# A change to a kernel

A Trainium2 kernel in Tile. Each change is traced through the code before it is run; then its result is given, and at the end why.

## The inputs

From the reference program:

~~~python
D_MODEL = 1024
BATCH = 1
SEQ = 256
DEPTH = 2
N_BRANCH = 4
HEAD_DIM = 64
BRANCH_WIDTH = D_MODEL // N_BRANCH
N_HEADS = BRANCH_WIDTH // HEAD_DIM
NORM_EPS = 1e-6
RW_DECAY_LORA = 64
RW_AAA_LORA = 64
RW_GATE_LORA = 128
RW_DECAY_SCALE = 0.606531
RW_LN_EPS = 64e-5
SB_BLOCK = 128
RET_CHUNK = 128
RET_GN_EPS = 1e-5
ROPE_BASE = 10000.0
CONV_WIDTH = 31
CONV_LN_EPS = 1e-5
D_FF = 2816
N_EXPERTS = 8
TOP_K = 2
D_FF_EXPERT = 1408
MOE_BLOCK = 256
RW_IN = 3 * BRANCH_WIDTH + RW_DECAY_LORA + RW_AAA_LORA + RW_GATE_LORA
SB_IN = 3 * BRANCH_WIDTH
RET_IN = 4 * BRANCH_WIDTH
CONV_IN = 2 * BRANCH_WIDTH
N_IN = RW_IN + SB_IN + RET_IN + CONV_IN
MIX_SPLITS = [RW_IN, RW_IN + SB_IN, RW_IN + SB_IN + RET_IN]
RW_SPLITS = [BRANCH_WIDTH, 2 * BRANCH_WIDTH, 3 * BRANCH_WIDTH,
             3 * BRANCH_WIDTH + RW_DECAY_LORA, 3 * BRANCH_WIDTH + RW_DECAY_LORA + RW_AAA_LORA]
DEPTH_2 = 1
N_HEADS_2 = 8
N_KV_GROUPS = 2
GROUP_SIZE = N_HEADS_2 // N_KV_GROUPS
CMP_STRIDE = 16
def setup_inputs(seed=0):
    out = dict(first_inputs(seed))
    for name, value in second_inputs(seed + 1).items():
        if name != "x":
            out[name + "_2"] = value
    return out
def setup_inputs(seed=0):
    import zlib
    import numpy as np
    out = dict(_drawn_inputs(seed))
    spreads = {}
    factors = {'rw_w2': 3.013,
     'rw_k_k': 15.136,
     'rw_ln_b': 8.0,
     'sb_q_norm': 3.072,
     'sb_k_norm': 2.737,
     'conv_b': 7.087,
     'conv_ln_b': 8.0,
     'q_norm_gain_2': 8.0,
     'k_norm_gain_2': 8.0,
     'cmp_b1_2': 8.0,
     'lru_ba_2': 64.0,
     'lru_bx_2': 45.236,
     'rel_bias_2': 5.845}
    for name, (base, spread) in spreads.items():
        noise = np.random.default_rng([zlib.crc32(name.encode()), seed]).standard_normal(out[name].shape)
        drawn = base * np.exp(spread * noise) if base else spread * noise
        out[name] = __import__('jax').numpy.asarray(drawn.astype(out[name].dtype))
    for name, factor in factors.items():
        out[name] = (out[name] * factor).astype(out[name].dtype)
    return out
~~~

## The kernel

This version passes the check below. Parts that the changes do not touch are left out, as marked.

~~~python
import math
from contextlib import ExitStack
import numpy as np
import concourse.bass as bass
import concourse.tile as tile
from concourse import mybir
F32 = mybir.dt.float32
F32R = mybir.dt.float32r
I32 = mybir.dt.int32
AF = mybir.ActivationFunctionType
OP = mybir.AluOpType
AX = mybir.AxisListType
PSUM = bass.MemoryType.PSUM
DRAM = bass.MemoryType.DRAM
P = 128
T = 256
# ... lines 17 to 19 left out
D = 1024
KC = 8
NEG = -1e30
_C = {}
def _constants():
# ... lines 25 to 27 left out
    same = (s // 64) == (t // 64)
# ... lines 29 to 31 left out
    mix = {}
# ... lines 33 to 38 left out
    mix["id64"] = (np.arange(P)[:, None] % 64 == np.arange(64)[None, :]).astype(f)
    mix["ntri"] = np.where(s >= t, -1.0, 0.0).astype(f)
    mix["lt"] = lt
    mix["neg"] = np.where(s < t, 0.0, NEG).astype(f)
    perm = np.zeros((P, P), f)
    perm[np.arange(P), (np.arange(P) // 64) * 64 + (d + 32) % 64] = 1.0
    mix["perm"] = perm
    inv = (10000.0 ** (-np.arange(0, 64, 2, dtype=np.float64) / 64)).astype(f)
    ang = (tt[None, :].astype(f) * inv[d % 32][:, None]).astype(np.float64)
    mix["cos"] = np.cos(ang).astype(f)
    mix["sin"] = (np.sin(ang) * np.where(d < 32, -1.0, 1.0)[:, None]).astype(f)
    mix["le"] = (s <= t).astype(f)
    lg = np.log(1.0 - 2.0 ** (-5.0 - np.arange(4)))
    pos = np.arange(2)[None, :, None] * P + np.arange(P)[:, None, None]
    mix["gs"] = (np.exp(-pos * lg) * 0.125).reshape(P, 8)
    mix["gt"] = np.exp(pos * lg).reshape(P, 8)
    ident = {"ident": (s == t), "bones": same}
    moe = {"mlt": lt, "iota": np.broadcast_to(np.arange(P, dtype=f), (P, P)),
           "io8": np.broadcast_to(np.tile(np.arange(8, dtype=f) - 8.0, 2), (P, 16)),
           "mfold": np.arange(P)[:, None] % 32 == np.arange(16)[None, :], "col8": np.broadcast_to(np.arange(32) == 8, (P, 32))}
    cm = np.zeros((P, 2, 16))
    for j in range(2):
        for c in range(15):
            cm[:, j, c] = (128 * j + np.arange(P) - (16 * c + 31)) >= 0
    nsa = {"cmask": cm.reshape(P, 32), "fold": np.arange(P)[:, None] % 32 == np.arange(32)[None, :]}
    res = {}
    for g, blocks in (("c_id", ident), ("c_mix", mix), ("c_moe", moe), ("c_nsa", nsa)):
        o = 0
        for k, v in blocks.items():
            _C[k] = (g, o, v.shape[1])
            o += v.shape[1]
        res[g] = np.ascontiguousarray(np.concatenate([np.asarray(v, f) for v in blocks.values()], axis=1))
    dist = 255 - np.arange(384)
    n = np.maximum(dist, 0)
    nf = np.maximum(n, 1).astype(f)
    large = 16 + (np.log(nf / f(16)) / f(math.log(128 / 16)) * f(16)).astype(np.int32)
    large = np.minimum(large, 31)
    bucket = np.where(n < 16, n, large)
    line = np.zeros((33, 384), f)
# ... lines 78 to 85 left out
def build(tc, I, out, dbg=None, upto=99):
    nc = tc.nc
    V, S, G = nc.vector, nc.scalar, nc.gpsimd
    dma = nc.sync.dma_start
    es = ExitStack()
    nosync = mybir.DependencyInfo(mybir.DependencyClass.NoSync, mybir.DependencyReason.DATA)
    def dump(name, ap):
        if dbg is not None and name in dbg:
            nc.gpsimd.dma_start(out=dbg[name], in_=ap)
    cp = es.enter_context(tc.tile_pool(name="cp", bufs=1))
    wp = es.enter_context(tc.tile_pool(name="wp", bufs=4))
    pp = es.enter_context(tc.tile_pool(name="pp", bufs=4, space=PSUM))
    dp = es.enter_context(tc.tile_pool(name="dp", bufs=1, space=DRAM))
    rec = [None]
    class Recorded:
        def __getattr__(self, name):
            def call(*a, **k):
                i = getattr(nc.tensor, name)(*a, **k)
                if rec[0] is not None:
                    rec[0].append(i)
                return i
            return call
    TE = Recorded()
    def behind_fill(chain, fill, places):
        for c, f in places:
# ... lines 111 to 116 stand in the diff
        if chain:
            k = id(b)
            if k in last_in and last_in[k][0] is b:
                tc.add_manual_dep(i.ins, last_in[k][1].ins.name, nosync, reason="bank order")
            last_in[k] = (b, i)
        return i
    ap_ = es.enter_context(tc.tile_pool(name="acts", bufs=1))
    ctile = {}
    late = {}
    def cload(g, pool, eng):
        ctile[g] = pool.tile(list(_CONST[g].shape), F32, name=g)
        eng.dma_start(out=ctile[g], in_=I[g])
    def C(k):
        g, o, n = _C[k]
        return ctile[g][:, o:o + n]
# ... lines 132 to 137 left out
    def loaded_rows(pool, items, name, eng, hold=lambda i: i):
        n = sum(r for _, _, r in items)
        rows = pool.tile([P, P], F32, name=name + "r", tag=name + "r", bufs=1)
# ... lines 141 to 152 left out
    def turned_columns(loaded, hold=lambda i: i):
        rows, n, where, name = loaded
# ... lines 155 to 157 left out
        hold(V.tensor_copy(out=cols[:, 0], in_=ps[:, :n]))
# ... lines 159 to 165 left out
        S.copy(out=hi, in_=src)
        V.tensor_sub(out=lo, in0=src, in1=hi)
    def wsplit(raw, k, n, perm=False):
        with tc.high_priority(offset=HP[0]):
            return wsplit_(raw, k, n, perm)
    HP = [0, 0]
    more = {"pool": None, "raw": 0, "split": 0, "few": 0, "lead": 0}
    turn = {"raw": 0, "split": 0}
    lead = {"n": 0, "ops": (), "hold": (), "late": None}
    behind = []
    def slot(kind, shapes):
# ... lines 177 to 180 left out
        at = min(more["lead"], own)
        if t_ < at or t_ >= at + 3:
            t_ -= 3 * (t_ >= at)
            return [more["pool"].tile(sh, dt, name=nm, tag=f"{nm}x{t_}", bufs=1) for nm, sh, dt in shapes]
        return [wp.tile(sh, dt, name=nm, tag=nm, bufs=3) for nm, sh, dt in shapes]
    def spare(pool, raw, split_, lead=0):
        more.update(pool=pool, raw=raw, split=split_, few=0, lead=lead)
        turn.update(raw=0, split=0)
    def wsplit_(raw, k, n, perm):
# ... lines 190 to 200 left out
        else:
            a = S.copy(out=h, in_=raw)
            i = V.tensor_sub(out=o, in0=raw, in1=h)
            if lead["n"]:
                lead["n"] -= 1
                if lead["late"] and not lead["n"]:
                    tc.add_manual_dep(i.ins, lead["late"].ins.name, nosync, reason="choice first")
                for x, y in zip((a, i), lead["ops"]):
                    tc.add_manual_dep(x.ins, y.ins.name, nosync, reason="activations first")
                for r in lead["hold"]:
                    tc.add_manual_dep(r.ins, i.ins.name, nosync, reason="first half first")
                lead["hold"] = ()
            if behind:
                tc.add_manual_dep(i.ins, behind.pop().ins.name, nosync, reason="norm first")
        return h, o
    def wload(src, k, n, rows=False, pinned=False):
        with tc.high_priority(offset=HP[1]):
            return wload_(src, k, n, rows, pinned)
    def wload_(src, k, n, rows, pinned):
        raw, = slot("raw", [("raw", [P, 2048], F32)])
# ... lines 221 to 235 left out
    def wstream(W, c0, cn, K, perm=False, rows=False, raw=None, pre=None):
# ... lines 237 to 241 left out
        for k0 in range(0, K, per):
            kn = min(per, K - k0)
            rs = slice(k0 * P, (k0 + kn) * P)
            src = [W[rs, a:a + w] for a, w in c0] if isinstance(c0, list) else W[rs, c0:c0 + cn]
            raw = pre.pop(0) if pre else wload(src, kn, cn, rows)
# ... lines 247 to 250 left out
                yield k0 + k1, ks, h, o
    def dense(W, c0, cn, K, act, jobs, perm=False, rows=False, raw=None, pre=None):
        kth = lambda a, kc: a[kc // 2][:, kc % 2] if isinstance(a, list) else a[:, kc]
        res, regions = [], []
        cur, used = None, 512
# ... lines 256 to 262 stand in the diff
                used += T
            else:
# ... lines 265 to 271 stand in the diff
                    used += n
                res.append((cur, aps))
        first = {}
        for k0, ks, h, o in wstream(W, c0, cn, K, perm, rows, raw, pre):
            for kk in range(ks):
                kc = k0 + kk
                ah, al = kth(act[0], kc), kth(act[1], kc)
                for b, isfirst, kind, off, n, ap, j in regions:
                    if kind == "T":
                        ps = ((h[:, kk, off:off + n], ah), (h[:, kk, off:off + n], al), (o[:, kk, off:off + n], ah))
                    else:
                        x0, x1 = ah[:, j * P:(j + 1) * P], al[:, j * P:(j + 1) * P]
                        ps = ((x0, h[:, kk, off:off + n]), (x0, o[:, kk, off:off + n]), (x1, h[:, kk, off:off + n]))
                    for q, (a, m) in enumerate(ps):
                        st = kc == 0 and q == 0
                        i = TE.matmul(ap, a, m, start=st and isfirst, stop=kc == K - 1 and q == 2, skip_group_check=True)
                        if st:
                            if isfirst:
                                first[id(b)] = i
                            else:
                                tc.add_manual_dep(i.ins, first[id(b)].ins.name, nosync, reason="bank order")
# ... lines 293 to 299 left out
        G.tensor_tensor(out=st[:, 1], in0=st[:, 0], in1=mhalf.to_broadcast([P, n]), op=OP.pow)
        return st[:, 1]
    def tok_scale(pool, sq, ns, mul, add, nm):
        b_ = bank()
# ... lines 304 to 310 left out
        V.tensor_copy(out=rb, in_=r.unsqueeze(2).to_broadcast([P, 2, P]))
        b_ = bank()
# ... lines 313 to 316 left out
        b_ = bank()
# ... lines 318 to 328 left out
        V.tensor_copy(out=rb[:w, :nt].rearrange("p a h d -> p (a h) d"), in_=r[:w].unsqueeze(2).to_broadcast([w, 2 * nt, 64]))
        b_ = bank()
# ... lines 331 to 333 left out
    def norm(gain, pool, tag, bufs, room=(), ahead=400, halves=False):
        early = [], []
        sums = None
        for q in range(4):
# ... lines 338 to 344 left out
            with tc.high_priority(offset=ahead):
                sq = room[q] if room else pool.tile([P, 2, T], F32, name="nsq", tag=tag, bufs=bufs)
# ... lines 347 to 350 left out
            if halves and q == 1:
                for r in late["residuals"][2:]:
                    tc.add_manual_dep(r.ins, i2.ins.name, nosync, reason="first half first")
# ... lines 354 to 356 left out
        with tc.high_priority(offset=ahead):
            rs = tok_scale(ap_, [sums[:, 0], sums[:, 1]], 2, 1.0 / D, 1e-6, "nrm")
            rsb = ap_.tile([P, T], F32, name="nrsb", tag="nrsb")
            S.copy(out=rsb, in_=rs)
        def finish():
            for q in range(4):
                hf = room[q] if room else pool.tile([P, 2, T], F32, name="nhf", tag=tag, bufs=bufs)
# ... lines 364 to 367 left out
        late.update(early=early, rsb=rsb[:, None, :].to_broadcast([P, 2, T]), finish=finish)
        return hh, hl
    def ln_rows(mp, y, eps_v, nm):
        st = mp.tile([P, 4, 8], F32, name=nm + "st")
        V.tensor_reduce(out=st[:, 0], in_=y, axis=AX.X, op=OP.add)
        V.tensor_scalar(st[:, 0], st[:, 0], -1.0 / 64, None, op0=OP.mult)
        V.tensor_tensor(out=y, in0=y, in1=st[:, 0].unsqueeze(2).to_broadcast([P, 8, 64]), op=OP.add)
        sq = mp.tile([P, 8, 64], F32, name=nm + "sq", tag="lnsq")
        S.activation(out=sq, in_=y, func=AF.Square)
        V.tensor_reduce(out=st[:, 1], in_=sq, axis=AX.X, op=OP.add)
        r = inv_sqrt(mp, st[:, 1], 8, 1.0 / 64, eps_v, nm + "is")
        V.tensor_tensor(out=y, in0=y, in1=r.unsqueeze(2).to_broadcast([P, 8, 64]), op=OP.mult)
# ... lines 380 to 384 left out
    TJ = [("T", 128 * c, 128) for c in range(4)]
    def run(g):
        for _ in g:
            pass
    def alternate(*gens):
        gens = list(gens)
        while gens:
            for g in list(gens):
                try:
                    next(g)
                except StopIteration:
                    gens.remove(g)
    def mix_layer(l):
        with ExitStack() as ls_:
            mg = ls_.enter_context(tc.tile_pool(name=f"mg{l}", bufs=1, reuse_waits="tile"))
            mp = ls_.enter_context(tc.tile_pool(name=f"mix{l}", bufs=1, reuse_waits="tile"))
            W = I["w_in"][l]
            pc = lambda k, half=0: start["pcd" if k == "dw" else "pcv"](k, l, 2, half)
            branch = {}
            tmp = lambda shape, nm, tag: mp.tile(shape, F32, name=nm, tag=tag)
            t2 = lambda nm, tag=None: mp.tile([P, 2, T], F32, name=nm, tag=tag or nm)
            hact = first_norm(mg, mp) if l == 0 else norm(gains("nm", l, 2), mg, "gth", 13)
            cload("c_mix", mp, nc.sync if l == 0 else nc.gpsimd)
            wa = mp.tile([P, 256], F32, name="wa")
            nc.gpsimd.dma_start(out=wa[0:64], in_=I["rw_w2"][l])
            nc.gpsimd.dma_start(out=wa[64:128], in_=I["rw_a2"][l])
# ... lines 411 to 417 left out
            for g in (1, 0):
                early = l == 1 and g == 1
                aps, bk = dense(W, g * 512, 512, KC, late["early"] if early else hact, TJ, pre=start["pre"][g] if l == 0 else None)
# ... lines 421 to 668 left out
                return mg.tile([P, 512], F32, name="gth", tag="gth", bufs=13)
            def stick():
                gq = mp.tile([P, 1], F32, name="gq")
                V.tensor_scalar(gq, pc("sq"), 0.125, None, op0=OP.mult)
# ... lines 673 to 694 left out
                with tc.high_priority(offset=1000):
                    for tm in sps:
                        lns.append(S.activation(out=tm, in_=tm, func=AF.Ln, bias=1.0))
                        tc.add_manual_dep(lns[-1].ins, e.ins.name, nosync, reason="one table")
                obs = []
                for hp in range(2):
                    for h in (2 * hp, 2 * hp + 1):
# ... lines 702 to 709 left out
                        tc.add_manual_dep(e.ins, lns[-1].ins.name, nosync, reason="one table")
# ... lines 711 to 737 left out
                V.tensor_tensor(out=vv, in0=vv, in1=C("gs").unsqueeze(2).to_broadcast([P, 8, 64]), op=OP.mult)
# ... lines 739 to 809 left out
            def gates(i):
                ths = []
                for g in range(2):
                    _, gb = dense(I["w_gate"][l, i], g * 512, 512, KC, hact, TJ)
                    for c in range(2):
                        th = mg.tile([P, 512], F32, name="gth", tag="gth", bufs=13)
# ... lines 816 to 818 left out
            def outputs(i, ths=None, merged=None):
                raw = wload(I["w_branch"][l, i], 2, 1024)
                res = []
                for g in range(2):
                    _, bb = dense(None, 0, 512, 2, branch[i], TJ, raw=raw[:, :, g * 512:(g + 1) * 512])
                    for c in range(2):
                        if ths is None:
                            res.append(mg.tile([P, 512], F32, name="gth", tag="gth", bufs=13))
# ... lines 827 to 844 left out
            for g in range(2):
                _, gb = dense(I["w_gate"][l, 0], g * 512, 512, KC, hact, TJ)
                if g:
                    HP[0], HP[1] = 0, 0
                for c in range(2):
                    q = 2 * g + c
                    th = mg.tile([P, 512], F32, name="gth", tag="gth", bufs=13)
                    S.activation(out=th, in_=gb[2 * c], func=AF.Tanh, scale=0.5)
                    V.scalar_tensor_tensor(th, th, 1.0, raw0[q], op0=OP.add, op1=OP.mult)
                    V.tensor_tensor(out=th, in0=merged[q], in1=th, op=OP.add)
                    split(th.rearrange("p (a b) -> p a b", b=T), mh[q], ml[q])
            for g in range(2):
                _, bb = dense(I["w_out"][l], g * 512, 512, KC, (mh, ml), TJ)
                for c in range(2):
                    residual(bb[2 * c], 4 * g + 2 * c)
            dump(f"xm{l}", xT)
    def residual(aps_banks, c2):
        xv = fl(xT[:, c2:c2 + 2])
        i = V.scalar_tensor_tensor(xv, aps_banks, 0.5, xv, op0=OP.mult, op1=OP.add)
        late["residuals"] = (late.get("residuals", []) + [i])[-4:]
    def late_loads(pool):
        rows = loaded_rows(pool, [("cw", I["conv_w_2"].rearrange("k (a b) -> (k a) b", b=P), 16)]
                      + [(k, I[nm].rearrange("(a b) -> a b", b=P), 4) for k, nm in
                         (("cb", "conv_b_2"), ("ba", "lru_ba_2"), ("bx", "lru_bx_2"), ("lam", "lru_lambda_2"))]
# ... lines 869 to 876 left out
        return rows, rb, lin
    def late_constants(pool, loaded):
        rows, rb, lin = loaded
# ... lines 880 to 882 left out
        S.activation(out=l1[:, 0], in_=pc2("lam"), func=AF.Abs)
        S.activation(out=l1[:, 0], in_=l1[:, 0], func=AF.Exp, scale=-1.0)
        V.tensor_scalar(l1[:, 1], l1[:, 0], 2.0, None, op0=OP.add)
        V.reciprocal(out=l1[:, 1], in_=l1[:, 1])
        V.tensor_tensor(out=l1[:, 0], in0=l1[:, 0], in1=l1[:, 1], op=OP.mult)
        V.tensor_tensor(out=l1[:, 1], in0=l1[:, 0], in1=l1[:, 0], op=OP.mult)
# ... lines 889 to 892 left out
        V.tensor_tensor(out=l1[:, 2], in0=l1[:, 2], in1=l1[:, 0], op=OP.mult)
# ... lines 894 to 896 left out
        pin(V.tensor_copy(out=rbb, in_=rb.unsqueeze(2).to_broadcast([33, 8, P])))
        lines = dp.tile([P, 8, 384], F32, name="lines")
        late.update(pc2=pc2, spl=spl, lines=lines)
# ... lines 900 to 916 left out
    def nsa_qkv(np_, W, hact):
# ... lines 918 to 924 left out
        V.tensor_tensor(out=ck, in0=bk[0].rearrange("p (a b) -> p a b", b=T), in1=late["rsb"], op=OP.mult)
        V.tensor_tensor(out=k2[:, 0], in0=a2, in1=late["rsb"][:, 0], op=OP.mult)
# ... lines 927 to 929 left out
        (a0, a1), _ = dense(W, [(1024, 256), (1792, 24)], 280, KC, late["early"], [("T", 0, 128), ("R", 128, 152)])
        late["finish"]()
        V.tensor_tensor(out=k2[:, 1], in0=a0, in1=late["rsb"][:, 0], op=OP.mult)
# ... lines 933 to 938 left out
        V.tensor_scalar(brg, brg, 0.25, 0.25, op0=OP.mult, op1=OP.add)
        _, bk = dense(W, 0, 512, KC, hact, tj, perm=True)
# ... lines 941 to 943 left out
    def silu_gate(np_, W, c0, hact, name, perm):
        fl = lambda a: a.rearrange("p a b -> p (a b)")
        _, bk = dense(W, c0, 512, KC, hact, TJ, perm=perm)
# ... lines 947 to 953 left out
        sq = np_.tile([P, 512], F32, name="hnsq", tag="hnsq", bufs=2)
        S.activation(out=sq[:, :n], in_=src, func=AF.Square)
# ... lines 956 to 1131 left out
        V.scalar_tensor_tensor(ri, ri, 1.0, uc, op0=OP.add, op1=OP.mult)
        a2 = np_.tile([P, 4, T], F32, name="la2", tag="lu")
        S.activation(out=a2, in_=ra, func=AF.Exp, scale=2.0)
        tn = np_.tile([P, 4, T], F32, name="ltn", tag="lbd")
        S.activation(out=tn, in_=ra, func=AF.Tanh, scale=-1.0)
        S.activation(out=ra, in_=ra, func=AF.Exp)
        V.scalar_tensor_tensor(tn, a2, 1.0, tn, op0=OP.add, op1=OP.mult)
        S.activation(out=tn, in_=tn, func=AF.Sqrt, scale=0.0625)
        V.tensor_tensor(out=ri, in0=ri, in1=tn, op=OP.mult)
# ... lines 1141 to 1144 left out
    def second():
        W = I["w_in_2"]
        with ExitStack() as ss_:
            gp = ss_.enter_context(tc.tile_pool(name="sg2", bufs=1, reuse_waits="tile"))
            np_ = ss_.enter_context(tc.tile_pool(name="nsa", bufs=1, reuse_waits="tile"))
# ... lines 1150 to 1165 left out
            box = {}
            def keep(k, g):
                box[k] = yield from g
            lg = keep("b", lru(np_, W, hact))
# ... lines 1170 to 1178 left out
            yb = box["b"]
# ... lines 1180 to 1189 left out
            for key, goff in (("b", 3864), ("a", 2840)):
                gate[key] = []
                for g in range(2):
                    _, gb = dense(W, goff + g * 512, 512, KC, hact, TJ)
# ... lines 1194 to 1201 left out
            for key, wname, act in (("b", "w_proj_b_2", (ybh, ybl)), ("a", "w_proj_a_2", (yah, yal))):
                for g in range(2):
                    _, bb = dense(I[wname], g * 512, 512, 4, act, TJ, rows=(key == "a"))
# ... lines 1205 to 1220 left out
            for g in range(2):
                (a0,), _ = dense(I["w_out_2"], g * 512, 512, KC, (mh, ml), [("R", 0, 512)])
# ... lines 1223 to 1226 left out
    def moe(gain):
        with ExitStack() as fs:
            fp = fs.enter_context(tc.tile_pool(name="moe", bufs=1, reuse_waits="tile"))
            own = 6, 2
            spare(fp, *own, 3)
            FE = 1408
            w13 = I["moe_w1"][0], I["moe_w3"][0]
            pre = [], []
            for n in range(own[0] + 2):
                c0, x, k = n // 4 * 512, n // 2 % 2, n % 2 * 4
                pre[x].append(wload(w13[x][0, k * P:(k + 4) * P, c0:c0 + 512], 4, 512, pinned=True))
            xg = fp.tile([P, 2, KC, 2, P], F32R, name="xg")
            hT = fp.tile([P, KC, T], F32, name="hT", tag="y", bufs=2)
            cload("c_moe", fp, nc.gpsimd)
            rt = fp.tile([P, KC, 32], F32, name="rt")
            G.memset(rt, 0.0)
            nc.gpsimd.dma_start(out=rt[:, :, 0:8], in_=I["router"][0].rearrange("(k p) e -> p k e", p=P))
            msq = [fp.tile([P, 2, T], F32, name="msq", tag="mth", bufs=3) for _ in range(3)]
            mu = fp.tile([P, 2, 11, P], F32R, name="mu")
            hr = [ap_.tile([P, 2, D], F32R, name=f"hr{x}", tag=t_, bufs=1) for x, t_ in enumerate(("acth", "actl"))]
            lg = bank("mm")
            rows = [[bank() for _ in range(2)] for _ in range(2)]
            for q in range(4):
                for c in range(2):
                    k = 2 * q + c
                    S.activation(out=hT[:, k], in_=xT[:, k], func=AF.Copy, scale=gain[:, k:k + 1])
                sq = msq.pop() if msq else fp.tile([P, 2, T], F32, name="msq", tag="mth", bufs=3)
                i = V.tensor_tensor(out=sq, in0=xT[:, 2 * q:2 * q + 2], in1=xT[:, 2 * q:2 * q + 2], op=OP.mult)
                if q == 1:
                    for r in late["residuals"][2:]:
                        tc.add_manual_dep(r.ins, i.ins.name, nosync, reason="first half first")
                for c in range(2):
                    k = 2 * q + c
                    for r, lhs, rhs in ((k % 4, rt[:, k], hT[:, k]), ((k + 2) % 4, C("col8"), sq[:, c])):
                        mm(lg, lg[r * 32:r * 32 + 32, :T], lhs, rhs, start=k < 2, stop=k > 5, chain=True)
                for c in range(2):
                    k = 2 * q + c
                    for j in range(2):
                        TE.transpose(rows[j][k // 4][:, k % 4 * P:(k % 4 + 1) * P], hT[:, k, j * P:(j + 1) * P], ident)
            io8 = C("io8").rearrange("p (a b) -> p a b", b=8)
            with tc.high_priority(offset=400):
                part = fp.tile([P, T], F32, name="part")
                S.copy(out=part, in_=lg[:, :T])
                b_ = bank("mm")
                for j in range(2):
                    mm(b_, b_[:, j * 16:(j + 1) * 16], part[:, j * P:(j + 1) * P], C("mfold"))
                lv = b_[:, :32].rearrange("p (j c) -> p j c", c=16)
                L0, L1 = lv[:, :, 0:8], fp.tile([P, 2, 8], F32, name="L1")
                bc8 = lambda a: a.unsqueeze(2).to_broadcast([P, 2, 8])
                hot = fp.tile([P, 2, 2, 8], F32, name="hot")
                mx = fp.tile([P, 2, 2], F32, name="mx")
                t1 = fp.tile([P, 2, 8], F32, name="t1")
                ix = fp.tile([P, 2], F32, name="ix")
                for q, L in enumerate((L0, L1)):
                    V.tensor_reduce(out=mx[:, q], in_=L, axis=AX.X, op=OP.max)
                    V.tensor_tensor(out=t1, in0=L, in1=bc8(mx[:, q]), op=OP.is_equal)
                    V.tensor_tensor(out=t1, in0=t1, in1=io8, op=OP.mult)
                    V.tensor_reduce(out=ix, in_=t1, axis=AX.X, op=OP.min)
                    V.tensor_tensor(out=hot[:, q], in0=io8, in1=bc8(ix), op=OP.is_equal)
                    if q == 0:
                        V.scalar_tensor_tensor(L1, hot[:, q], -3e38, L0, op0=OP.mult, op1=OP.add)
                        rs = inv_sqrt(fp, lv[:, :, 8], 2, 1.0 / D, 1e-6, "mrs")
                msk = fp.tile([P, 2, 8], F32, name="msk")
                picked = V.tensor_tensor(out=msk, in0=hot[:, 0], in1=hot[:, 1], op=OP.add)
                b_ = bank("mm")
                m16 = msk.rearrange("p a b -> p (a b)")
                mm(b_, b_[:, 0:16], C("mlt"), m16, stop=False, chain=True)
                mm(b_, b_[:, 8:16], ones, msk[:, 0], start=False, chain=True)
                mm(b_, b_[:, 16:32], ones, m16, start=False, chain=True)
                pos = fp.tile([P, 2, 8], F32, name="pos")
# ... lines 1297 to 1316 stand in the diff
                V.tensor_scalar(ix, g12[:, 1], 1.0, None, op0=OP.add)
                V.reciprocal(out=g12[:, 0], in_=ix)
                V.tensor_tensor(out=g12[:, 1], in0=g12[:, 1], in1=g12[:, 0], op=OP.mult)
                V.tensor_tensor(out=gate, in0=hot[:, 0], in1=bc8(g12[:, 0]), op=OP.mult)
                V.tensor_tensor(out=t1, in0=hot[:, 1], in1=bc8(g12[:, 1]), op=OP.mult)
                V.tensor_tensor(out=gate, in0=gate, in1=t1, op=OP.add)
                V.tensor_scalar(gate, gate, 0.5, None, op0=OP.mult)
            def gather(e0, off, box, both=False):
                Q = fp.tile([P, 2, 2, P], F32R, name="Q", tag="Q")
                at = pos[:, :, e0:e0 + 2]
                if off:
                    pe_ = fp.tile([P, 2, 2], F32, name="pe_", tag="pe_", bufs=2)
                    V.tensor_scalar(pe_, at, float(-off), None, op0=OP.add)
                    at = pe_
                late["Q"] = V.tensor_tensor(out=Q, in0=C("iota")[:, None, None, :].to_broadcast([P, 2, 2, P]), in1=at.unsqueeze(3).to_broadcast([P, 2, 2, P]), op=OP.is_equal)
                pieces = [(q, x) for q in range(4) for x in range(2)]
                for q, x in sorted(pieces, key=lambda p: p[1]) if both else pieces:
                    b_ = bank()
                    for c in range(2):
                        kc = q * 2 + c
                        for j in range(2):
                            mm(b_, b_[:, c * T:(c + 1) * T], hr[x][:, j, kc * P:(kc + 1) * P], Q[:, j].rearrange("p a b -> p (a b)"), start=j == 0, stop=j == 1, chain=True)
                    dst = xg[:, x, 2 * q:2 * q + 2].rearrange("p k e t -> p (k e t)")
                    if both and x:
                        V.tensor_copy(out=dst, in_=b_)
                    else:
                        S.copy(out=dst, in_=b_)
                    yield
                Qf = Q.bitcast(F32)
                b_ = bank()
                for e in range(2):
                    for j in range(2):
                        TE.transpose(b_[:, e * T + j * P:e * T + (j + 1) * P], Qf[:, j, e], ident)
                pt_ = fp.tile([P, 2, T], F32R, name="pt_", tag="pt_", bufs=2)
                S.copy(out=pt_.rearrange("p a b -> p (a b)"), in_=b_)
                yield
                b_ = bank()
                for e in range(2):
                    for j in range(2):
                        mm(b_, b_[:, e:e + 1], Qf[:, j, e], gate[:, j, e0 + e:e0 + e + 1], start=j == 0, stop=j == 1, chain=True)
                gs = fp.tile([P, 2], F32, name="gs", tag="gs", bufs=2)
# ... lines 1358 to 1364 stand in the diff
                turned = []
                def turn_(c0, cn, th):
                    b_ = bank()
                    nb = cn // P
                    for c in range(nb):
                        TE.transpose(b_[:, c * P:(c + 1) * P], th[:, c * P:(c + 1) * P], ident)
                    f0 = c0 // P
                    split(b_[:, :cn].rearrange("p (a b) -> p a b", b=P), uh[:, f0:f0 + nb], ul[:, f0:f0 + nb])
                for c0 in range(0, FE, 512):
                    cn = min(512, FE - c0)
                    ((a_,),), _ = dense(w13[0][e], c0, cn, KC, xge, [("S", 0, cn)], pre=pre[0])
                    th = fp.tile([P, 512], F32, name="mth", tag="mth", bufs=3)
                    S.activation(out=th[:, :cn], in_=a_, func=AF.Tanh, scale=0.5)
                    V.scalar_tensor_tensor(th[:, :cn], th[:, :cn], 1.0, a_, op0=OP.add, op1=OP.mult)
                    if c0 == 0 and between:
                        between()
                    if turned:
                        turn_(*turned.pop())
# ... lines 1383 to 1389 stand in the diff
                    for kk in range(ks):
                        kc = k0 + kk
                        for hf in range(2):
                            cs = slice(hf * 512, (hf + 1) * 512)
                            for q, (x_, m_) in enumerate(((uh[:, kc], h[:, kk, cs]), (uh[:, kc], o[:, kk, cs]), (ul[:, kc], h[:, kk, cs]))):
# ... lines 1395 to 1400 stand in the diff
                    S.activation(out=y[:, 0, hs], in_=yb[hf], func=AF.Copy, scale=gs)
                    V.scalar_tensor_tensor(y[:, 1, hs], yb[hf], gs, y[:, 0, hs], op0=OP.mult, op1=OP.subtract)
                return y
            def scatter(parts):
                if not parts:
                    return
                for q in range(4):
                    b_ = bank()
                    for c in range(2):
                        cs = slice((2 * q + c) * P, (2 * q + c + 1) * P)
                        ps = [(y[:, x, cs], pt_) for y, pt_ in parts for x in range(2)]
                        for n, (y_, pt_) in enumerate(ps):
# ... lines 1413 to 1421 stand in the diff
                ready, steps = [], None
                if i == 0 or e == 7:
                    ready, pending = pending, []
# ... lines 1425 to 1448 stand in the diff
    ones = cp.tile([P, P], F32, name="ones")
    V.memset(ones, 1.0)
    smallc = cp.tile([P, 8], F32, name="smallc")
    V.memset(smallc, -0.5)
    mhalf = smallc[:, 0:1]
    xT = cp.tile([P, KC, T], F32, name="xT")
    start = {}
    def rows_turned(src, q):
        ps = bank()
        for c in range(2):
            for j in range(2):
                k = (2 * q + c) * P
                TE.transpose(ps[:, c * T + j * P:c * T + (j + 1) * P], src[j][k // 512][:, k % 512:k % 512 + P], ident)
        return ps
    def first_norm(mg, mp):
        half = lambda: [[mg.tile([P, 512], F32, name="gth", tag="gth", bufs=13) for _ in range(2)] for _ in range(2)]
# ... lines 1465 to 1476 left out
        V.tensor_tensor(out=xs[:, 0], in0=xs[:, 0], in1=xs[:, 1], op=OP.add)
        rs = inv_sqrt(mp, xs[:, 0], 2, 1.0 / D, 1e-6, "xis")
# ... lines 1479 to 1502 left out
    gains = lambda *a: start["gains"](*a)
    for l in range(2):
# ... lines 1505 to 1509 left out
        if l == 0:
            with ExitStack() as fs:
                fp = fs.enter_context(tc.tile_pool(name="ffn", bufs=2, reuse_waits="tile"))
# ... lines 1513 to 1515 left out
                first = {}
                F = 2816
                def down(f0, uh, ul):
                    for k0, ks, h, o in wstream(I["ffn_w2"][0][f0 * P:(f0 + 2) * P], 0, 1024, 2):
                        for kk in range(ks):
                            kc = f0 + k0 + kk
                            a0, a1 = uh[:, k0 + kk], ul[:, k0 + kk]
                            for b in range(KC):
                                acc = accs[b // 2][:, (b % 2) * T:(b % 2 + 1) * T]
                                cs = slice(b * P, (b + 1) * P)
                                for q, (x_, m_) in enumerate(((h[:, kk, cs], a0), (h[:, kk, cs], a1), (o[:, kk, cs], a0))):
# ... lines 1527 to 1530 left out
                                    elif st:
                                        tc.add_manual_dep(i.ins, first[b // 2].ins.name, nosync, reason="bank order")
                ready = []
                for g0 in range(0, F, 512):
                    cn = min(512, F - g0)
                    jobs = [("T", 128 * c, 128) for c in range(cn // P)]
                    _, ba = dense(I["ffn_w1"][0], g0, cn, KC, hact if g0 else late["early"], jobs)
# ... lines 1538 to 1603 left out
~~~

## The check

Each version is built for the chip and then run in the instruction-level simulator with its race detector on. The run must end, and the outputs must be finite and agree with the reference within bounds. A version can fail by a data race, a semaphore race, a deadlock, NaN or inf, wrong values, a read of memory that it has not written, or a refusal by the build. The simulator fills memory that was never written with NaN and refuses most reads of bytes that still belong to an earlier tile. Tile gives a tile its slot at its first write; tiles of one tag take their slots in the order in which the code first writes them, while other ready work may be reordered; a deadlock over slots is found when the kernel is built.

## Change 1, to the kernel above

~~~diff
--- before.py
+++ after.py
@@ -111,6 +111,7 @@
             tc.add_manual_dep(chain[c].ins, fill[f].ins.name, nosync, reason="filled")
     def bank(tag="mx"):
         return pp.tile([P, 512], F32, name=tag, tag=tag, bufs=4)
+    into = ["mm"]
     last_in = {}
     def mm(b, ap, lhsT, rhs, start=True, stop=True, chain=False):
         i = TE.matmul(ap, lhsT, rhs, start=start, stop=stop, skip_group_check=True)
@@ -256,7 +257,7 @@
         for kind, off, n in jobs:
             if kind == "T":
                 if used + T > 512:
-                    cur, used = bank("mm"), 0
+                    cur, used = bank(into[0]), 0
                 ap = cur[:n, used:used + T]
                 regions.append((cur, used == 0, kind, off, n, ap, 0))
                 res.append((cur, ap))
@@ -265,7 +266,7 @@
                 aps = []
                 for j in range(2 if kind == "R" else 1):
                     if used + n > 512 or n == 512:
-                        cur, used = bank("mm"), 0
+                        cur, used = bank(into[0]), 0
                     ap = cur[:, used:used + n]
                     regions.append((cur, used == 0, kind, off, n, ap, j))
                     aps.append(ap)
@@ -1297,20 +1298,22 @@
                 V.scalar_tensor_tensor(pos, b_[:, 0:16].rearrange("p (a b) -> p a b", b=8), 1.0, msk, op0=OP.add, op1=OP.mult)
                 V.tensor_scalar(pos, pos, 1.0, None, op0=OP.subtract)
                 cnt = fp.tile([P, 2, 8], F32, name="cnt")
-                V.tensor_copy(out=cnt, in_=b_[:, 16:32].rearrange("p (a b) -> p a b", b=8))
-                V.tensor_tensor(out=cnt[:, 0], in0=cnt[:, 0], in1=cnt[:, 1], op=OP.add)
-                V.tensor_reduce(out=cnt[:, 1, 0:1], in_=cnt[:, 0], axis=AX.X, op=OP.max)
                 cnti = fp.tile([P, 1], I32, name="cnti")
-                V.tensor_copy(out=cnti, in_=cnt[:, 1, 0:1])
-                for j in range(2):
-                    for hf in range(2):
-                        hs = slice(hf * 512, (hf + 1) * 512)
+                counted = b_
+                lows = []
+                for hf in range(2):
+                    hs = slice(hf * 512, (hf + 1) * 512)
+                    for j in range(2):
                         S.activation(out=hr[0][:, j, hs], in_=rows[j][hf], func=AF.Copy, scale=rs[:, j:j + 1])
-                        i = V.scalar_tensor_tensor(hr[1][:, j, hs], rows[j][hf], rs[:, j:j + 1], hr[0][:, j, hs], op0=OP.mult, op1=OP.subtract)
-                        tc.add_manual_dep(i.ins, picked.ins.name, nosync, reason="choice first")
+                        lows.append(V.scalar_tensor_tensor(hr[1][:, j, hs], rows[j][hf], rs[:, j:j + 1], hr[0][:, j, hs], op0=OP.mult, op1=OP.subtract))
+                        tc.add_manual_dep(lows[-1].ins, picked.ins.name, nosync, reason="choice first")
             g12 = fp.tile([P, 2, 2], F32, name="g12")
             gate = fp.tile([P, 2, 8], F32, name="gate")
             def gates():
+                V.tensor_copy(out=cnt, in_=counted[:, 16:32].rearrange("p (a b) -> p a b", b=8))
+                V.tensor_tensor(out=cnt[:, 0], in0=cnt[:, 0], in1=cnt[:, 1], op=OP.add)
+                V.tensor_reduce(out=cnt[:, 1, 0:1], in_=cnt[:, 0], axis=AX.X, op=OP.max)
+                V.tensor_copy(out=cnti, in_=cnt[:, 1, 0:1])
                 V.tensor_sub(out=g12[:, 1], in0=mx[:, 1], in1=mx[:, 0])
                 V.tensor_tensor(out=g12[:, 1], in0=g12[:, 1], in1=rs, op=OP.mult)
                 S.activation(out=g12[:, 1], in_=g12[:, 1], func=AF.Exp)
@@ -1358,7 +1361,7 @@
                 V.tensor_copy(out=gs, in_=b_[:, 0:2])
                 box[:] = pt_, gs
                 yield
-            def ffn(e, gs, pre=(None, None), between=None, steps=None):
+            def ffn(e, gs, pre=(None, None), between=None, steps=None, other=None):
                 w2 = I["moe_w2"][0, e]
                 xge = xg[:, 0, :, e % 2], xg[:, 1, :, e % 2]
                 uh, ul = mu[:, 0], mu[:, 1]
@@ -1383,7 +1386,7 @@
                     ((c_,),), _ = dense(w13[1][e], c0, cn, KC, xge, [("S", 0, cn)], pre=pre[1])
                     V.tensor_tensor(out=th[:, :cn], in0=th[:, :cn], in1=c_, op=OP.mult)
                     turned.append((c0, cn, th))
-                yb = [bank(), bank()]
+                yb = [bank("mm" if other else "mx") for _ in range(2)]
                 for k0, ks, h, o in wstream(w2, 0, 1024, 11):
                     if k0 == 2:
                         turn_(*turned.pop())
@@ -1395,6 +1398,8 @@
                                 mm(None, yb[hf], x_, m_, start=kc == 0 and q == 0, stop=kc == 10 and q == 2)
                         if steps:
                             next(steps, None)
+                if other:
+                    other()
                 y = fp.tile([P, 2, D], F32R, name="y", tag="y", bufs=2)
                 for hf in range(2):
                     hs = slice(hf * 512, (hf + 1) * 512)
@@ -1413,9 +1418,30 @@
                             mm(b_, b_[:, c * T:(c + 1) * T], y_, pt_, start=n == 0, stop=n == len(ps) - 1, chain=True)
                     xv = xT[:, 2 * q:2 * q + 2].rearrange("p a b -> p (a b)")
                     V.tensor_tensor(out=xv, in0=b_, in1=xv, op=OP.add)
+            def beyond():
+                held = dict(more), dict(turn)
+                more["few"] = 1
+                with tc.If(full > P):
+                    into[0] = "mx"
+                    for e in range(8):
+                        if e % 2 == 0:
+                            box = []
+                            run(gather(e, P, box))
+                        y = ffn(e, box[1][:, e % 2:e % 2 + 1])
+                        scatter([(y, box[0][:, e % 2])])
+                into[0] = "mm"
+                more.update(held[0])
+                turn.update(held[1])
             now, nxt, pending = [], [], []
+            with tc.high_priority(offset=400):
+                first = gather(0, 0, now, True)
+                next(first)
+                for r in lows[1:]:
+                    tc.add_manual_dep(r.ins, late["Q"].ins.name, nosync, reason="slots first")
+                for _ in range(7):
+                    next(first)
             gates()
-            run(gather(0, 0, now, True))
+            run(first)
             lead.update(n=2, ops=(), hold=(), late=late["Q"])
             for e in range(8):
                 i = e % 2
@@ -1425,24 +1451,14 @@
                 if i and e < 7:
                     nxt = []
                     steps = gather(e + 1, 0, nxt)
-                y = ffn(e, now[1][:, i:i + 1], pre, lambda a=ready: scatter(a), steps)
+                if e == 7:
+                    full = nc.values_load(cnti[0:1, 0:1], min_val=0, max_val=T)
+                y = ffn(e, now[1][:, i:i + 1], pre, lambda a=ready: scatter(a), steps, beyond if e == 7 else None)
                 pending.append((y, now[0][:, i]))
                 if steps:
                     run(steps)
                     now = nxt
             scatter(pending)
-            full = nc.values_load(cnti[0:1, 0:1], min_val=0, max_val=T)
-            held = dict(more), dict(turn)
-            more["few"] = 1
-            with tc.If(full > P, preferred_fallthrough_block=False):
-                for e in range(8):
-                    if e % 2 == 0:
-                        box = []
-                        run(gather(e, P, box))
-                    y = ffn(e, box[1][:, e % 2:e % 2 + 1])
-                    scatter([(y, box[0][:, e % 2])])
-            more.update(held[0])
-            turn.update(held[1])
             spare(None, 0, 0)
     cload("c_id", cp, nc.sync)
     ident, bones = C("ident"), C("bones")
~~~

### Trace

1. The hunks in order.
- `into = ["mm"]` is new, and `dense` takes its PSUM tag from it in both branches over the jobs.
- In `moe`, the four operations on `cnt`/`cnti` move into `gates()` and read the bank through `counted`. The `hr` evacuation runs hf outer, j inner, and collects `lows`.
- `ffn` gains `other`. With it, `yb` comes from "mm", and `other()` runs after the w2 stream and before `y`.
- `beyond()` holds the old `tc.If` body with `into[0] = "mx"`.
- Eight pieces of `gather(0)` are issued at priority 400, with `lows[1:]` made dependent on `late["Q"]`. Then come `gates()` and `run(first)`.
- `values_load` moves before `ffn(7)`, and the trailing If is removed.

2. Can `counted` be stale? `b_` is the "mm" bank whose columns 0:32 the three `mm` calls write. `b_` is rebound later, but `counted = b_` is taken before that and `gates()` closes over it. Between that point and `gates()` only `gather` allocates, and it calls `bank()`, tag "mx". The read in `gates()` is an accessor, so the release waits for it. Columns 16:32 are written by `b_[:, 16:32], ones, m16, start=False`, after the `start` matmul cleared that bank. VectorE reads fp32 PSUM with one PSUM input. Closed.

3. Does `hr` get every block? The pairs (hf, j) are (0,0), (0,1), (1,0), (1,1): four blocks of 512 columns, each read from `rows[j][hf]`. `rows[j][k // 4]` was filled with the matching indices. The scale `rs[:, j:j+1]` is unchanged. Only the order differs.

4. Does `lows[1:]` after Q close a cycle? `next(first)` runs as far as the first yield: Q, then a bank, four matmuls and one copy. Q reads `iota` and `pos` (`off` is 0), neither of which comes from `hr`. `pos` comes after `picked` and does not read `rows`. So Q waits on no `lows`. The first piece needs an "mx" slot while all four are held by `rows`. `lows[0]` reads `rows[0][0]`, is not made dependent on `late["Q"]`, and with its `S.activation` frees that bank. The other three are freed after Q. With `both=True`, pieces 0 to 3 read only `hr[0]`; pieces 4 to 7 read `hr[1]`, each after the `lows` that write its columns. Both instructions of the added edge are on VectorE, so a NoSync edge is served by queue order, and no data passes over it. No cycle.

5. Does the count of yields fit? One `next` plus seven gives eight, the eight (q, x) pieces. The rest of the generator transposes Q, writes `pt_`, and reads `gate` for `gs`. `gates()` stands before `run(first)`, so `gate` is written first. `box[:] = pt_, gs` fills `now` before `now[1]` is read at e=0. Good.

6. `values_load(cnti...)` at e=7 follows the int copy in `gates()`. The dependence is tracked, and `full` is bound before `beyond` is called. The `If` uses it after the w2 stream. The default for the dropped fallthrough argument is not printed; it concerns block layout.

7. PSUM during `ffn(7)`. Up to `yb`, `a_` and `c_` cycle through four "mm" slots. The last pair is released after `th` is computed, and two slots are enough for `yb`. The last `turn_` uses "mx", and `steps` is None. At `other()` both `yb` banks are complete and unread. Inside the If, `dense` draws "mx", inner `yb` draws "mx" because `other` is None, and `turn_`, `gather` and `scatter` draw "mx". Nothing there writes "mm". The inner peak is two `yb` plus one `turn_` bank, with dense banks already evacuated: within four. The start flag of an inner matmul clears bits only in its own bank, so the two held sums survive.

8. What else in SBUF lives across the If? `gs` and `pt_` of `gather(6)` are read after it: `scale=gs` in `ffn(7)` and the final `scatter(pending)`. Both tags have bufs=2. Main gathers run for e0 = 0, 2, 4, 6. At the If, the tile of 4 has been released: y4 and y5 were scattered by e=6's `between`. One slot is held by 6.
- Inner gather 0 takes the free slot.
- Inner gather 2 needs another. If slots rotated strictly it would want 6's slot, whose last reader stands after the If, and that would be a deadlock.
- Tile allocates from a free pool of released slots at first write. Inner 0's `pt_` had its last reader in the scatter of inner expert 1, and its `gs` in expert 1's evacuation. Both precede inner gather 2, so that slot is back.
- Inner 4 and 6 repeat this.
One slot cycles while one is held. The suspicion closes on the free pool; it would return under rotation.

9. `y`, bufs=2: `ready` at e=7 is [y6], scattered by `between` inside `ffn(7)` before the If. `pending` is empty then, and y7's tile is made after `other()`. Inner `y` tiles are each scattered at once. Two slots suffice, and y7 then takes a freed one.

10. `xg` and `mu` are single tiles overwritten inside the If. `ffn(7)`'s dense reads of `xg[..., 1]` and its w2 reads of `mu` all stand before `other()`, so the overwrites wait for them. Nothing after the If reads either for expert 7: `y` comes from `yb` and `gs`. `Q` is one slot; its last outer readers are the gather(6) transposes and `gs` matmuls. `gate` and `pos` are only read.

11. Weight slots: the w2 generator is exhausted before `other()`, so no raw or split tile is held. `beyond` saves `more` and `turn`, sets `few`, and restores both, as the removed code did. The body of `slot` is partly left out. `into[0]` returns to "mm" before anything later calls `dense`.

12. Values: the If adds overflow slots to `xT` through `scatter`, and y7 is added afterwards. Additions commute apart from rounding. `box` inside is separate from `now`, so expert 7 keeps its own `pt_` and gain. ScalarE then VectorE evacuate `yb` after the If, with `y[:, 0]` written before it is subtracted.

13. Weighing: no race appears, since each moved read stays a tracked access, and no unwritten read was found. The riskiest new hold is `gather(6)`'s `pt_`/`gs` across the If with two slots, closed by `bufs=2` with allocation from released slots. The next is `yb` held in "mm", closed by `into[0] = "mx"`. The forecast is a pass, and a build-time slot deadlock is the main alternative.

Verdict before the run: it passes the check (chance of passing: 77 in 100).

### Result

The version deadlocked.

~~~text
DeadlockException: Deadlock detected!
Tile pt__12823 (needed by I-12765, BassTileConditionalBlock from kernel.py::1424) is waiting for a slot of tag 'pt_' (without tag= or offset=, a tile's tag is its name) of pool 'moe' (bufs=2); only 1 of that tag's slots is held (by pt__11794), but this control-flow block can't start until as many are free as its body uses.
Tile raw_16975 (needed by I-16976, InstDMACopy from kernel.py::227) is waiting for a slot of tag 'raw' (without tag= or offset=, a tile's tag is its name) of pool 'wp' (bufs=3); all of that tag's slots are held by raw_16774, raw_16844, raw_16928.
If the tiles on a line above must be live at the same time, raise bufs= for their tag or give some of them another tag.
  line 1616, in kernel: with tile.TileContext(nc) as tc:
~~~

## Trying a fix

The message says that `pt__12823`, needed by the conditional block I-12765, lacks a slot of `pt_` (bufs=2): one is held, by `pt__11794`, and the block starts only when as many are free as its body uses. The body's four gathers use two. Change 1 passes `beyond` to `ffn(7)` as `other`, so the block precedes `scatter(pending)`, the last reader of `gather(6)`'s `pt_`, and that reader waits for the block. Step 8 assumed slot by slot allocation; the block can't start until as many `pt_` slots are free as its body uses. `gs`, read after `other()` by `scale=gs`, has the same fault. The `raw` line likely follows from it. The body must use only free slots. Splitting each tag by gather parity, with the body on the even one, supplies this without more tile space.

~~~diff
--- before.py
+++ after.py
@@ -1351,5 +1351,5 @@
                     for j in range(2):
                         TE.transpose(b_[:, e * T + j * P:e * T + (j + 1) * P], Qf[:, j, e], ident)
-                pt_ = fp.tile([P, 2, T], F32R, name="pt_", tag="pt_", bufs=2)
+                pt_ = fp.tile([P, 2, T], F32R, name="pt_", tag=f"pt_{0 if off else e0 // 2 % 2}", bufs=1)
                 S.copy(out=pt_.rearrange("p a b -> p (a b)"), in_=b_)
                 yield
@@ -1358,5 +1358,5 @@
                     for j in range(2):
                         mm(b_, b_[:, e:e + 1], Qf[:, j, e], gate[:, j, e0 + e:e0 + e + 1], start=j == 0, stop=j == 1, chain=True)
-                gs = fp.tile([P, 2], F32, name="gs", tag="gs", bufs=2)
+                gs = fp.tile([P, 2], F32, name="gs", tag=f"gs{0 if off else e0 // 2 % 2}", bufs=1)
                 V.tensor_copy(out=gs, in_=b_[:, 0:2])
                 box[:] = pt_, gs
~~~

Main gathers 0 and 4 take the even tags, 2 and 6 the odd ones. Before the block, expert 5 has finished with the even tiles, while `gather(6)` keeps the odd ones. Inside, each gather's tiles die before the next gather's are written, so one slot suffices. `y`, `mth` and "mx" appear free at the block's start. The left-out body of `slot` remains a risk: a weight tag may hide a second deadlock. A pass is likelier. Chance of passing: 80 in 100.

The patched version passed the check.

The pass confirms that keeping the body off `gather(6)`'s slots removes the deadlock, and the `raw` wait went with it; the patched version was not run on a chip. The patch cures the fault for the check. It gives up any overlap inside the body between one gather's `pt_` and `gs` and the next's. The `gs` hunk was not tested alone. By the same reasoning a separate tag for the body would be another mend, at the cost of tile space.

## Why change 1 failed

A `tc.If` is scheduled as one discrete unit, so the slots that its body's inner tiles use must be free at its start; that they must all be free at once comes from the message, and the order from the code. In the passing kernel `scatter(pending)` stood before the `If`, so the last readers of `pt_` and `gs` came first and both slots of each could be released.

On a chip. The build stops while the instructions are being ordered, so no program exists and nothing reaches a chip.

The trace in hindsight. Step 8 found the right tile and then closed the doubt wrongly: "One slot cycles while one is held. The suspicion closes on the free pool". It never checked how a control-flow block acquires its slots. Setting `bufs=2`, the body's gathers and the later `scatter(pending)` side by side would have shown one free slot against two used.

Step 7's "within four" and step 9's "Two slots suffice" used the same peak count. Their results hold because no outer "mx" bank or `y` tile is live across the block: `yb` is in "mm", y6 is scattered before it, and y7 comes after it. Step 13 ranked this hold as the riskiest but repeated the false closure. In step 2, "`b_` is rebound later" is not so: the later assignments to `b_` are locals of `gather`, `turn_` and `scatter`. The step's result stands, since `counted` names the same bank.

To carry over. When a `tc.If` moves to a point where outer tiles are still to be read after it, list every tag under which its body also makes tiles and require that all the slots those inner tiles use be free at entry, not one at a time.
